# Transformer layer with three attention branches and routed experts

A Trainium2 kernel in raw Bass, and a series of changes to it. Each change is traced through the code, then its result is given.

The kernel runs one layer for 256 prompt tokens and 32 sample tokens: norms, projections, three attention branches with caches, gates, an output projection and a router that picks 4 of 32 experts. Each engine has its own instruction stream, and semaphores order them; `link` makes an engine wait for the result of the instruction it is given. Expert work goes in blocks of 64 rows: 32 blocks always run, and up to 18 overflow blocks run under `If(b < n_blk)`. In a block the tensor engine gathers tokens through `sel` and multiplies them by the weight slices that the sync engine loads into `ring`, while the scalar engine copies `bank(5)` to `y_sb` and stores it in `y_dram`. At the end pool gathers the rows named by `r_idx`, and the vector engine adds them to `x_v` with the weights in `r_gate`.

## The inputs

The reference program's inputs, by name, type and shape:

~~~text
x_prompt: float32 [1, 256, 1024]
x_sample: float32 [8, 4, 1024]
cache_swa_k: float32 [1, 8, 128, 2, 64]
cache_swa_v: float32 [1, 8, 128, 2, 64]
cache_dil_k: float32 [1, 8, 2048, 4, 64]
cache_dil_v: float32 [1, 8, 2048, 4, 64]
cache_mem_k: float32 [1, 8, 256, 4, 64]
cache_mem_v: float32 [1, 8, 256, 4, 64]
mem_prompt: float32 [1, 256, 1024]
norm_attn: float32 [1, 1024]
norm_mem: float32 [1, 1024]
w_in: float32 [1, 1024, 5376]
w_mem_kv: float32 [1, 1024, 512]
sinks: float32 [1, 8]
w_br_a: float32 [1, 512, 1024]
w_br_b: float32 [1, 256, 1024]
w_br_c: float32 [1, 256, 1024]
w_out: float32 [1, 1024, 1024]
norm_ffn: float32 [1, 1024]
w_router: float32 [1, 1024, 32]
b_router: float32 [1, 32]
w_gate_up: float32 [1, 32, 1024, 2048]
b_gate_up: float32 [1, 32, 2048]
w_down: float32 [1, 32, 1024, 1024]
b_down: float32 [1, 32, 1024]
norm_final: float32 [1024]
~~~

## The kernel

This version passes the check below. Parts that the changes do not touch are left out, as marked.

~~~python
from contextlib import ExitStack
import numpy as np
import concourse.bass as bass
from concourse import mybir
F32 = mybir.dt.float32
BF16 = mybir.dt.bfloat16
I32 = mybir.dt.int32
U32 = mybir.dt.uint32
ALU = mybir.AluOpType
ACT = mybir.ActivationFunctionType
AX = mybir.AxisListType
P = 128
D = 1024
KC = D // P
SEQ = 256
NB_S, NQ_S = 8, 4
NS = NB_S * NQ_S
PAST = 2048
HD = 64
NTOK = [P, P, NS]
TOK0 = [0, P, 2 * P]
TT = SEQ + NS
WIN_A = 128
GROUPS = ((128, 1), (512, 4), (2048, 16))
NE = 32
TOPK = 4
BT = 64
NOV = (TT * TOPK) // BT
NBLK = NE + NOV
EPS = 1e-5
LIMIT = 7.0
ALPHA = 1.702
QSCALE = HD ** -0.5
NEG = -1e30
LB, LA, LM = 2048, 128, 256
NKR = 7
GATE0 = 2304
NSM_B = 512 + 512 + 128 + 3 * NS
NSM_A = LA + NS
def constants():
    cols, at = [], {}
    def put(name, a):
        a = np.asarray(a, np.float32).reshape(P, -1)
        at[name] = (sum(c.shape[1] for c in cols), a.shape[1])
        cols.append(a)
# ... lines 46 to 83 left out
CONST_AT = constants()[1]
NCONST = sum(n for _, n in CONST_AT.values())
def build(nc, d):
    es = ExitStack()
    with es:
        def sb(name, cols, dt=F32):
            return es.enter_context(nc.sbuf_tensor(name, [P, cols], dt))[:, :]
        def sem(name):
            return es.enter_context(nc.semaphore(name))
        SLOT = 2048
# ... lines 94 to 109 left out
        small = sb("small", 8 + 2 + NE)
        def const(name, n=P):
            a, w = CONST_AT[name]
            return cst[0:n, a:a + w]
# ... lines 114 to 118 left out
        qw = aux[:, 4256:7136].rearrange("p (u r c n) -> p u r c n", u=2, r=2, c=12)
        qn = aux[:, 7136:7904].rearrange("p (r c n) -> p r c n", r=2, c=12)
        gate_area = ring[:, 8 * SLOT:12 * SLOT]
        gT = gate_area[:, 0:24 * TT].rearrange("p (m t) -> p m t", t=TT)
# ... lines 123 to 144 left out
        rt = qT
        sel = cring[:, 0:192].rearrange("p (t s) -> p t s", s=BT)
        g_min, g_sig, u_clip, act = [cring[:, 192 + 512 * n:704 + 512 * n] for n in range(4)]
        xTe = cring[:, 2240:2752].rearrange("p (k s) -> p k s", s=BT)
        aTe = cring[:, 2752:3264].rearrange("p (q m) -> p q m", m=P)
        y_sb = cring[:, 3264:3776]
# ... lines 151 to 154 left out
        ps = es.enter_context(nc.psum_tensor("ps", [P, 8 * 512], F32))
        def bank(i, n=1):
            return ps[:, i * 512:(i + n) * 512]
        y_dram = nc.dram_tensor("expert_rows", (NBLK * BT, D), F32, kind="Internal").ap()
        names = """x_in mem_in cst_in small_in late_in wblk0_in wblk1_in kc0_in kc1_in
        out_dma copy_dma v_self a_self p_self sumsq root rstd hn_done tr_done tr_evicted proj_done
        proj_evicted rope_done gate_done gate_evicted gates_ready
        scores_done stat_ready exp_done p_ready pt_done pt_evicted pv_done o_evicted
        qw_ready kt_done ktv_evicted kta_evicted s_scores_b s_scores_done s_stat s_exp s_p_ready s_pt_done s_pt_evicted
        s_pv_done s_o_evicted br_done merged wout_done x2_done rt_done rt_evicted rank_lhs rank_done
        nov_done ov_done tables bias_raw_in bias_hi bias_ready
        sel_ready gath_done xt_ready gu_done g_ready sig_ready act_ready at_done at_evicted
        y_done y_evicted y_stored slices_used selb_ready
        gain_in zero_rows rows_ready gath_in comb fin_done idx_ready""".split()
        S = {n: sem(n) for n in names}
        slice_in = [sem(f"slice{k}_in") for k in range(12)]
        block = es.enter_context(nc.Block())
        W_QKV, W_MEM, W_GATE, W_BR, W_OUT = range(5), 5, range(6, 12), (12, 13), (14, 15)
        wblk_dmas = [4 if i in W_BR else 1 for i in range(16)]
        def wblk_ready(eng, i):
            eng.wait_ge(S[f"wblk{i % 2}_in"], 16 * sum(wblk_dmas[i % 2:i + 1:2]))
        def wait_wblk_used(eng, i):
            if i <= W_MEM:
                eng.wait_ge(S["proj_done"], min(3 * i + 3, 17))
            elif i in W_GATE:
                eng.wait_ge(S["gate_done"], 4 * (i - 5))
            elif i in W_BR:
                eng.wait_ge(S["br_done"], 4 * (i - 11))
            else:
                eng.wait_ge(S["wout_done"], 3 * (i - 13))
# ... lines 185 to 187 left out
        NU = len(units)
        C_HEADS = (0, 2, 1, 3)
        def unit_shape(u):
            t, br, _ = units[u]
            nk = 2 * P if br == "c" or t == 1 else P
            return (3 if br == "b" else 4), nk
        def unit_probs(u):
            n, nk = unit_shape(u)
            return probs[:, (u % 2) * 1024:(u % 2) * 1024 + n * nk].rearrange("p (n k) -> p n k", k=nk)
        def unit_psum(u):
            n, nk = unit_shape(u)
            return bank(2 * (u % 2), 2)[:, 0:n * nk].rearrange("p (n k) -> p n k", k=nk)
        def st(u, kind, n=4):
            return stat[:, 12 * u + 4 * kind:12 * u + 4 * kind + n]
        norm_st = stat[:, 180:204]
        s_st = stat[:, 204:256]
        def head_pair(src, t, pair):
            return src[0:NTOK[t], t, pair * P:(pair + 1) * P]
# ... lines 206 to 214 left out
        TR_H, TR_Q = 10, 13
# ... lines 216 to 224 left out
        def tr_bank(g):
            return bank(6 + g % 2) if g < TR_H else bank(g % 2)
        def tr_view(g):
            pieces, dst, _ = tr_groups[g]
            n = pieces[0].shape[0]
            return tr_bank(g)[:, 0:len(pieces) * n].rearrange("p (c n) -> p c n", n=n)
        def cache_b(s):
            return s[:, 0:NKR * 256].rearrange("p (r n) -> p r n", n=256)
        def cache_a(s):
            return s[:, 1792:1920]
        def cache_c(s):
            return s[:, 1920:2432].rearrange("p (r n) -> p r n", n=256)
        def kt_group(s, gi):
            cb, cc = cache_b(s), cache_c(s)
            return [
                ([cb[:, r, 0:P] for r in range(4)], 0),
                ([cb[:, r, P:2 * P] for r in range(4)], 1024),
                ([cb[:, r, 0:P] for r in range(4, 7)] + [cache_a(s)], 512),
                ([cb[:, r, P:2 * P] for r in range(4, 7)], 1536),
                ([cc[:, r, m * P:(m + 1) * P] for m in range(2) for r in range(2)], 1920),
            ][gi]
        SP = bank(0, 4)
        SC_B = SP[:, 0:NSM_B]
        SC_C = SP[:, NSM_B:NSM_B + LM]
        SC_A = SP[:, 1536:1536 + 2 * NSM_A].rearrange("p (v n) -> p v n", n=NSM_A)
        PR_B = s_probs[:, 0:NSM_B]
        PR_C = s_probs[:, NSM_B:NSM_B + LM]
        PR_A = s_probs[:, NSM_B + LM:NSM_B + LM + 2 * NSM_A].rearrange("p (v n) -> p v n", n=NSM_A)
        SO = bank(6)
        SO_A = SO[:, 0:256].rearrange("p (v j t) -> p v j t", v=2, j=4)
        SO_B = SO[:, 256:384].rearrange("p (m r t) -> p m r t", m=2, r=2)
        SO_C = SO[:, 384:512].rearrange("p (m r t) -> p m r t", m=2, r=2)
        def area(a, *shape):
            n = int(np.prod(shape))
            v = rt[:, a:a + n]
            if len(shape) == 2:
                return v.rearrange("p (a b) -> p a b", b=shape[1])
            if len(shape) == 3:
                return v.rearrange("p (a b c) -> p a b c", b=shape[1], c=shape[2])
            return v
# ... lines 265 to 289 left out
        SMALL_IN = 16 * 14
        KV_OUT = 16 * 10
        GATES_FIRST = 4
        GATES_AFTER_BATCH = (0, 2, 4, 6)
        def evict_kt(eng, b, gi, copy, done):
            g = 5 * b + gi
            eng.wait_ge(S["kt_done"], g + 1)
            if b >= 1:
                eng.wait_ge(S["s_scores_b"], b)
            pieces, at = kt_group(cslot[b % 2], gi)
            n = len(pieces) * P
            copy(kTs[:, at:at + n], bank(4 + g % 2)[:, 0:n]).then_inc(S[done], 1)
        @block.sync
        def _(sp):
# ... lines 304 to 308 left out
            def load_wblk(i):
# ... lines 310 to 327 left out
                else:
                    n = slice(512 * (i - 14), 512 * (i - 13))
                    sp.dma_start(dst, w_out[:, :, n]).then_inc(s, 16)
            copies = [(x, b) for x in ("k", "v") for b in range(NB_S)]
            def copy_cache():
                if copies:
                    x, b = copies.pop(0)
                    n = (LB - NQ_S) * 256
                    src = d[f"cache_dil_{x}"][0, b].rearrange("r h n -> (r h n)")[NQ_S * 256:]
                    dst = d[f"dil_{x}_s"][0, b].rearrange("r h n -> (r h n)")[0:n]
                    sp.dma_start(dst.rearrange("(a n) -> a n", a=64), src.rearrange("(a n) -> a n", a=64)) \
                        .then_inc(S["copy_dma"], 16)
            for i in range(16):
                load_wblk(i)
                if i >= 4:
                    copy_cache()
                    if i % 4 == 3:
                        copy_cache()
            while copies:
                copy_cache()
            for x in "kv":
                n = (LA - NQ_S) * 128
                src = d[f"cache_swa_{x}"][0].rearrange("b r h n -> b (r h n)")[:, NQ_S * 128:]
                dst = d[f"swa_{x}_s"][0].rearrange("b r h n -> b (r h n)")[:, 0:n]
                sp.dma_start(dst.rearrange("b (a n) -> b a n", a=16), src.rearrange("b (a n) -> b a n", a=16)) \
                    .then_inc(S["copy_dma"], 16)
            def load_slice(k, e):
                dst = ring[:, k * SLOT:(k + 1) * SLOT]
                if k < 8:
                    src = d["w_gate_up"][0, e, k * P:(k + 1) * P, :]
                else:
                    src = d["w_down"][0, e, (k - 8) * 2 * P:(k - 7) * 2 * P, :].rearrange("(c p) n -> p c n", p=P)
                    dst = dst.rearrange("p (c n) -> p c n", c=2)
                return sp.dma_start(dst, src)
# ... lines 362 to 370 left out
            def load_dyn(k, e):
                dst = ring[:, k * SLOT:(k + 1) * SLOT]
                if k < 8:
                    src = d["w_gate_up"][0][bass.ds(e, 1), k * P:(k + 1) * P, :].rearrange("o p n -> (o p) n")
                else:
                    src = d["w_down"][0][bass.ds(e, 1), (k - 8) * 2 * P:(k - 7) * 2 * P, :] \
                        .rearrange("o (c p) n -> (o p) c n", p=P)
                    dst = dst.rearrange("p (c n) -> p c n", c=2)
                return sp.dma_start(dst, src)
            def slice_free(k, b):
                if k < 11:
                    sp.wait_ge(S["slices_used"], 11 * b + (k - 10))
                else:
                    sp.wait_ge(S["y_done"], b)
# ... lines 385 to 388 left out
            sp.wait_ge(S["tables"], 1)
            n_blk = sp.value_load(r_tab[0:1, NOV:NOV + 1], min_val=NE, max_val=NBLK)
            with sp.Fori(NE, NBLK) as b:
                with sp.If(b < n_blk):
# ... lines 393 to 398 left out
        def _(pool):
            chain = [0]
            def link(ins):
                chain[0] += 1
                ins.then_inc(S["p_self"], 1)
                pool.wait_ge(S["p_self"], chain[0])
            pool.dma_start(mem_tok, d["mem_prompt"][0].rearrange("(t p) n -> p t n", p=P)).then_inc(S["mem_in"], 16)
            n_small = 0
            for dst, src in [(gain_v[:, 0, :], d["norm_attn"][0].rearrange("(k p) -> p k", p=P)),
                             (gain_v[:, 1, :], d["norm_mem"][0].rearrange("(k p) -> p k", p=P)),
                             (gain_v[:, 2, :], d["norm_ffn"][0].rearrange("(k p) -> p k", p=P)),
                             (sink_p, d["sinks"].to_broadcast([P, 8])),
                             (b_rt, d["b_router"].to_broadcast([P, NE]))]:
                pool.dma_start(dst, src, allow_slow_non_contiguous=True).then_inc(S["small_in"], 16)
                n_small += 1
            for j in range(4):
                for v in range(2):
                    pool.dma_start(sink_s[32 * j:32 * j + 32, v:v + 1],
                                   d["sinks"][:, 4 * v + j:4 * v + j + 1].to_broadcast([32, 1]),
                                   allow_slow_non_contiguous=True).then_inc(S["small_in"], 16)
                    n_small += 1
            pool.dma_start(wrt_v, d["w_router"][0].rearrange("(k p) e -> p k e", p=P)).then_inc(S["small_in"], 16)
            n_small += 1
            assert 16 * n_small == SMALL_IN
            pool.memset(aux[:, 4256:7904], 0.0).then_inc(S["p_self"], 1)
            chain[0] += 1
            pool.wait_ge(S["p_self"], chain[0])
            pool.dma_start(y_dram[NE * BT:, :].rearrange("(r p) n -> p r n", p=P),
                           aux[:, 4256:4256 + D].unsqueeze(1).to_broadcast([P, NOV * BT // P, D])) \
                .then_inc(S["zero_rows"], 16)
            pool.wait_ge(S["zero_rows"], 16)
            def load_cache(i):
                x, b = "kv"[i // NB_S], i % NB_S
                s, sm = cslot[i % 2], S[f"kc{i % 2}_in"]
                if 2 <= i < NB_S + 2:
                    pool.wait_ge(S["kt_done"], 5 * (i - 1))
                elif i >= NB_S + 2:
                    pool.wait_ge(S["s_pv_done"], i - 1 - NB_S)
                src = d[f"cache_dil_{x}"][0, b].rearrange("r h n -> r (h n)")
                cb = cache_b(s)
                pool.dma_start(cb[:, 0:4, :], src[1536:2048].rearrange("(r p) n -> p r n", p=P)).then_inc(sm, 16)
                far = src[0:1536].rearrange("(r q s) n -> r q s n", r=3, s=16)
                for r in range(3):
                    pool.dma_start(cb[:, 4 + r, :], far[r, :, 0:4, :]).then_inc(sm, 16)
                pool.dma_start(cache_a(s), d[f"cache_swa_{x}"][0, b].rearrange("r h n -> r (h n)")).then_inc(sm, 16)
                pool.dma_start(cache_c(s), d[f"cache_mem_{x}"][0, b].rearrange("(r p) h n -> p r (h n)", p=P)).then_inc(sm, 16)
# ... lines 445 to 460 left out
            for i in range(NB_S, 2 * NB_S):
                load_cache(i)
            pool.wait_ge(S["s_scores_done"], 1)
            pool.dma_start(bias_raw[:, 0:2048], d["b_gate_up"][0]).then_inc(S["bias_raw_in"], 16)
            pool.dma_start(bias_raw[:, 2048:3072], d["b_down"][0]).then_inc(S["bias_raw_in"], 16)
            pool.wait_ge(S["idx_ready"], 1)
            n_blk = pool.value_load(r_tab[0:1, NOV:NOV + 1], min_val=NE, max_val=NBLK)
            pool.dma_start(g_final, d["norm_final"].unsqueeze(0).to_broadcast([P, D])).then_inc(S["gain_in"], 16)
            pool.wait_ge(S["y_stored"], 32 * n_blk)
            pool.tensor_tensor(r_idxf, r_idxf, const("ones")[:, 0:3 * TOPK], ALU.subtract).then_inc(S["rows_ready"], 1)
            pool.wait_ge(S["rows_ready"], 1)
            pool.tensor_copy(r_idx, r_idxf).then_inc(S["rows_ready"], 1)
            pool.wait_ge(S["rows_ready"], 2)
            for j in range(3 * TOPK):
                t = j // TOPK
                n = NTOK[t]
                pool.indirect_dma_start(
                    out=ring[0:n, j * D:(j + 1) * D], out_offset=None, in_=y_dram[:, :],
                    in_offset=bass.IndirectOffsetOnAxis(ap=r_idx[0:n, j:j + 1], axis=0),
                ).then_inc(S["gath_in"], 16)
                pool.wait_ge(S["gath_in"], 16 * (j + 1))
        @block.scalar
        def _(act_e):
            chain = [0]
            def link(ins):
                chain[0] += 1
                ins.then_inc(S["a_self"], 1)
                act_e.wait_ge(S["a_self"], chain[0])
            def sumsq_and_scale(src, dst, n_rows, col, junk):
                act_e.activation(junk, src, ACT.Square, accum_out=norm_st[0:n_rows, col:col + 1]).then_inc(S["sumsq"], 1)
            tiles = [(x_v, h_v, t, NTOK[t]) for t in range(3)] + [(mem_tok, mem_tok, t, P) for t in range(2)]
            act_e.wait_ge(S["x_in"], 32)
            act_e.wait_ge(S["v_self"], 1)
            for n, (src, dst, t, rows) in enumerate(tiles):
                if n == 3:
                    act_e.wait_ge(S["mem_in"], 16)
                junk = h_v if n < 3 else memT.rearrange("p k t -> p (k t)").rearrange("p (t n) -> p t n", n=D)
                sumsq_and_scale(src[0:rows, t, :], None, rows, n, junk[0:rows, t, :])
            act_e.wait_ge(S["rstd"], 1)
            act_e.wait_ge(S["sumsq"], 5)
            link(act_e.activation(norm_st[:, 8:13], norm_st[:, 8:13], ACT.Sqrt))
            act_e.sem_inc(S["root"], 1)
# ... lines 503 to 548 left out
            gate_n = [0]
            def evict_gate():
                m = gate_n[0]
                gate_n[0] += 1
                act_e.wait_ge(S["gate_done"], m + 1)
                act_e.activation(gT[:, m, :], bank(7)[:, 0:TT], ACT.Copy).then_inc(S["gate_evicted"], 1)
# ... lines 555 to 570 left out
            def pt_view(u):
                t, br, h = units[u]
                n, nk = unit_shape(u)
                m = 1 if br == "b" else 4
                return bank(4, 2).rearrange("p (c x) -> p c x", x=512)[:, 0:nk // P, 0:m * P], \
                    pT.rearrange("p (c x) -> p c x", x=512)[:, 0:nk // P, 0:m * P]
            def evict_pt(u):
                act_e.wait_ge(S["pt_done"], u + 1)
                if u >= 1:
                    act_e.wait_ge(S["pv_done"], u)
                src, dst = pt_view(u)
                act_e.activation(dst, src, ACT.Copy).then_inc(S["pt_evicted"], 1)
# ... lines 583 to 598 left out
            for _ in range(GATES_FIRST):
                evict_gate()
            exps(0)
            for u in range(NU):
                if u + 1 < NU:
                    exps(u + 1)
                evict_gate()
                evict_pt(u)
                evict_o(u)
            for b in range(NB_S):
                for gi in range(5):
                    g = 5 * b + gi
                    if g % 2 == 0:
                        continue
                    evict_kt(act_e, b, gi, lambda o, i: act_e.activation(o, i, ACT.Copy), "kta_evicted")
                if b in GATES_AFTER_BATCH:
                    evict_gate()
            evict_gate()
            evict_gate()
            act_e.wait_ge(S["s_stat"], 1)
            act_e.activation(PR_B, PR_B, ACT.Exp, bias=s_st[:, 0:1], accum_out=s_st[:, 4:5])
            for v in range(2):
                act_e.activation(PR_A[:, v, :], PR_A[:, v, :], ACT.Exp, bias=s_st[:, 2 + v:3 + v],
                                 accum_out=s_st[:, 6 + v:7 + v])
            act_e.activation(s_st[:, 8:10], s_st[:, 8:10], ACT.Exp)
            act_e.activation(PR_C, SC_C, ACT.Exp, bias=s_st[:, 1:2], accum_out=s_st[:, 5:6]).then_inc(S["s_exp"], 1)
            for g in range(4):
                act_e.wait_ge(S["s_pt_done"], g + 1)
                if g < 3:
                    n = 4 if g < 2 else 3
                    ins = act_e.activation(pT_s[:, 4 * g:4 * g + n, :],
                                           bank(4 + g % 2)[:, 0:n * P].rearrange("p (c q) -> p c q", q=P), ACT.Copy)
                else:
                    ins = act_e.activation(pT_n, bank(5)[0:NS, 0:3 * P].rearrange("p (c q) -> p c q", q=P), ACT.Copy)
                ins.then_inc(S["s_pt_evicted"], 1)
            act_e.wait_ge(S["gate_evicted"], 24)
            g3 = gT.rearrange("p (r m) t -> p m r t", r=3)
            for m in range(8):
                act_e.activation(g3[:, m], g3[:, m], ACT.Sigmoid).then_inc(S["gates_ready"], 1)
            for t in range(3):
                act_e.wait_ge(S["x2_done"], t + 1)
                if t == 0:
                    act_e.wait_ge(S["merged"], 8)
                    act_e.wait_ge(S["br_done"], 8)
                sumsq_and_scale(x_v[0:NTOK[t], t, :], None, NTOK[t], t, h_v[0:NTOK[t], t, :])
# ... lines 644 to 654 left out
            def act_block(b):
# ... lines 656 to 661 left out
                act_e.wait_ge(S["y_stored"], 32 * b)
                act_e.activation(y_sb, bank(5), ACT.Copy).then_inc(S["y_evicted"], 1)
                act_e.wait_ge(S["y_evicted"], b + 1)
                for h in range(2):
                    act_e.dma_start(y_dram[bass.ds(b * BT, BT), h * 512:(h + 1) * 512],
                                    y_sb[64 * h:64 * h + 64, :]).then_inc(S["y_stored"], 16)
            with act_e.Fori(0, NE) as b:
                act_block(b)
            act_e.wait_ge(S["tables"], 1)
            n_blk = act_e.value_load(r_tab[0:1, NOV:NOV + 1], min_val=NE, max_val=NBLK)
            with act_e.Fori(NE, NBLK) as b:
                with act_e.If(b < n_blk):
                    act_block(b)
            for t in range(3):
                act_e.wait_ge(S["comb"], 4 * t + 4)
                r = NTOK[t]
                sumsq_and_scale(x_v[0:r, t, :], None, r, t, ring[0:r, (4 * t) * D:(4 * t + 1) * D])
# ... lines 679 to 681 left out
            act_e.sem_inc(S["root"], 1)
            act_e.wait_ge(S["fin_done"], 2)
            act_e.dma_start(d["y_p"][0].rearrange("(t p) n -> p t n", p=P), x_v[:, 0:2, :]).then_inc(S["out_dma"], 16)
            act_e.wait_ge(S["fin_done"], 3)
            act_e.dma_start(d["y_s"].rearrange("b i n -> (b i) n"), x_v[0:NS, 2, :]).then_inc(S["out_dma"], 16)
            act_e.wait_ge(S["out_dma"], KV_OUT + 32)
        @block.tensor
        def _(pe):
            def transposes(g):
                pieces, _, _ = tr_groups[g]
                v = tr_view(g)
                for j, src in enumerate(pieces):
                    n = src.shape[0]
                    ins = pe.transpose(v[:, j, :], src, ident[0:n, 0:n])
                ins.then_inc(S["tr_done"], 1)
# ... lines 697 to 723 left out
            def gate_tile():
                m = gate_n[0]
                gate_n[0] += 1
                blk = 6 + m // 4
                if m % 4 == 0:
                    wblk_ready(pe, blk)
                if m >= 1:
                    pe.wait_ge(S["gate_evicted"], m)
                for k in range(KC):
                    ins = pe.matmul(bank(7)[:, 0:TT], wblk[blk % 2][:, k, (m % 4) * P:(m % 4 + 1) * P],
                                    hT_v[:, k, :], start=(k == 0), stop=(k == KC - 1))
                ins.then_inc(S["gate_done"], 1)
# ... lines 736 to 766 left out
            def p_transposes(u):
                t, br, h = units[u]
                n, nk = unit_shape(u)
                pr = unit_probs(u)
                pe.wait_ge(S["p_ready"], u + 1)
                if u >= 1:
                    pe.wait_ge(S["pt_evicted"], u)
                for c in range(nk // P):
                    for j in range(1 if br == "b" else 4):
                        ins = pe.transpose(bank(4 + c)[:, j * P:(j + 1) * P], pr[:, j, c * P:(c + 1) * P], ident)
                ins.then_inc(S["pt_done"], 1)
# ... lines 778 to 829 left out
                def add(out, lhs, rhs, start):
                    return pe.matmul(out, lhs, rhs, start=start, stop=last, skip_group_check=True)
# ... lines 832 to 932 left out
            for t in range(3):
                for k in range(KC):
                    ins = pe.matmul(bank(0)[0:NTOK[t], t * NE:(t + 1) * NE], hT_v[:, k, TOK0[t]:TOK0[t] + NTOK[t]],
                                    wrt_v[:, k, :], start=(k == 0), stop=(k == KC - 1))
                ins.then_inc(S["rt_done"], 1)
            pe.wait_ge(S["rank_lhs"], 2)
            for t in range(3):
                for t2 in range(t + 1):
                    ins = pe.matmul(bank(1)[:, t * NE:(t + 1) * NE], const("tri") if t2 == t else const("ones"),
                                    r_mask[:, t2, :], start=(t2 == 0), stop=(t2 == t))
            for t in range(3):
                ins = pe.matmul(bank(1)[0:NE, 128:129], r_mask[:, t, :], const("ones")[:, 0:1],
                                start=(t == 0), stop=(t == 2))
            ins.then_inc(S["rank_done"], 1)
            pe.wait_ge(S["rank_lhs"], 3)
            pe.matmul(bank(2)[:, 0:NE], r_novT[0:NE, :], const("tri", NE)[:, 0:NE], start=True, stop=True)
            pe.matmul(bank(2)[:, NE:2 * NE], r_novT[0:NE, :], const("tri_incl", NE)[:, 0:NE],
                      start=True, stop=True).then_inc(S["ov_done"], 1)
            def gather(b):
                pe.wait_ge(S["sel_ready"], b + 1)
                for c in range(KC):
                    for t in range(3):
                        n = NTOK[t]
                        ins = pe.matmul(bank(6)[:, c * BT:(c + 1) * BT], h_v[0:n, t, c * P:(c + 1) * P],
                                        sel[0:n, t, :], start=(t == 0), stop=(t == 2))
                ins.then_inc(S["gath_done"], 1)
            def pe_block(b):
# ... lines 960 to 968 left out
                    for u in range(2):
                        for h in range(2):
                            a = k * SLOT + u * D + h * 512
                            ins = pe.matmul(bank(u)[64 * h:64 * h + 64, :], xTe[:, k, :], ring[:, a:a + 512],
                                            start=False, stop=(k == KC - 1), skip_group_check=True)
                    if k < KC - 1:
                        ins.then_inc(S["slices_used"], 1)
                    else:
                        ins.then_inc(S["gu_done"], 1)
                pe.wait_ge(S["y_evicted"], b)
                for h in range(2):
                    ins = pe.matmul(bank(5)[64 * h:64 * h + 64, :], sel_b[:, :],
                                    bias3[0:96, 2 * D + h * 512:2 * D + (h + 1) * 512], start=True, stop=False,
                                    skip_group_check=True)
                ins.then_inc(S["slices_used"], 1)
                gather(b + 1)
                pe.wait_ge(S["act_ready"], b + 1)
                for q in range(4):
                    ins = pe.transpose(bank(4)[:, q * P:(q + 1) * P], act[:, q * P:(q + 1) * P], ident)
# ... lines 988 to 1001 left out
            pe.wait_ge(S["tables"], 1)
            n_blk = pe.value_load(r_tab[0:1, NOV:NOV + 1], min_val=NE, max_val=NBLK)
            with pe.Fori(NE, NBLK) as b:
                with pe.If(b < n_blk):
                    pe_block(b)
        @block.vector
        def _(v):
            chain = [0]
            def link(ins):
                chain[0] += 1
                ins.then_inc(S["v_self"], 1)
                v.wait_ge(S["v_self"], chain[0])
            def inverse_roots(n, step, n_sumsq):
                ms, root, inv = norm_st[:, 0:n], norm_st[:, 8:8 + n], norm_st[:, 16:16 + n]
# ... lines 1016 to 1028 left out
            def evict_tr(g, seq):
                pieces, dst, gain = tr_groups[g]
                v.wait_ge(S["tr_done"], seq + 1)
                src = tr_view(g)
                if gain is None:
                    ins = v.tensor_copy(dst, src)
                else:
                    ins = v.tensor_tensor(dst, src, gain.unsqueeze(2).to_broadcast(list(src.shape)), ALU.mult)
                ins.then_inc(S["tr_evicted"], 1)
# ... lines 1038 to 1042 left out
            for t in range(3):
# ... lines 1044 to 1047 left out
                for src, nh in ((q_tok[0:r, t, 0:1280], 20), (kv[0:r, t, 0:384], 6)):
                    hv = src.rearrange("p (h n) -> p h n", n=HD)
                    x1, x2 = hv[:, :, 0:8], hv[:, :, 8:16]
                    T = [tmp[0:r, n * 160:n * 160 + nh * 8].rearrange("p (h n) -> p h n", n=8) for n in range(4)]
# ... lines 1052 to 1084 left out
            def unit_norm(u):
# ... lines 1086 to 1097 left out
                link(v.reciprocal(st(u, 2), st(u, 1)))
                v.tensor_tensor(pr, pr, st(u, 2).unsqueeze(2).to_broadcast([P, 4, nk]), ALU.mult).then_inc(S["p_ready"], 1)
            unit_stats(0)
            for u in range(NU):
# ... lines 1102 to 1130 left out
            v.tensor_scalar(PR_C, PR_C, s_st[:, 13:14], None, ALU.mult)
            link(v.tensor_tensor(PR_A, PR_A, s_st[:, 14:16].unsqueeze(2).to_broadcast([P, 2, NSM_A]), ALU.mult))
            v.sem_inc(S["s_p_ready"], 1)
            v.wait_ge(S["s_pv_done"], NB_S)
# ... lines 1135 to 1144 left out
            for part in range(3):
                dst = bias3[32 * part:32 * part + 32, :]
                link(v.tensor_copy(dst, bias_raw))
                if part < 2:
                    link(v.tensor_tensor(bias_raw, bias_raw, dst, ALU.subtract))
            v.sem_inc(S["bias_ready"], 1)
            for dt in range(8):
# ... lines 1152 to 1168 left out
            for g in range(6):
                pieces, dst, _ = tr_groups[g]
                v.wait_ge(S["tr_done"], TR_H + TR_Q + g + 1)
                src = tr_view(g)
                c = 4 * (g % 2)
                v.tensor_tensor(dst, src, gain_v[:, 2, c:c + 4].unsqueeze(2).to_broadcast(list(src.shape)), ALU.mult) \
                    .then_inc(S["tr_evicted"], 1)
            link(v.memset(rt[:, 0:96], 0.0))
            for t in range(3):
                r = NTOK[t]
                v.wait_ge(S["rt_done"], 3)
                ins = v.tensor_tensor(r_lg[0:r, t, :], bank(0)[0:r, t * NE:(t + 1) * NE], b_rt[0:r, :], ALU.add)
            link(ins)
            for t in range(3):
                link(v.max(r_mx[:, t, :], r_lg[:, t, :]))
                link(v.max_index(r_ix[:, t, :], r_mx[:, t, :], r_lg[:, t, :]))
            link(v.tensor_tensor(r_d4, r_mx[:, :, 0:4], r_mx[:, :, 0:1].to_broadcast([P, 3, 4]), ALU.subtract))
            v.sem_inc(S["rank_lhs"], 1)
            link(v.tensor_copy(r_ixf, r_ix))
            link(v.tensor_copy(r_sum.unsqueeze(1).rearrange("p a b -> p (a b)"), const("valid")))
            link(v.tensor_copy(r_gate, r_ixf[:, :, 0:4]))
            ix12 = r_gate.rearrange("p t j -> p (t j)")
            link(v.tensor_tensor(r_oh, const("iota_e").unsqueeze(1).to_broadcast([P, 12, NE]),
                                 ix12.unsqueeze(2).to_broadcast([P, 12, NE]), ALU.is_equal))
            link(v.tensor_reduce(r_mask, r_oh.rearrange("p (t j) e -> p t e j", j=4), AX.X, ALU.add))
            link(v.tensor_tensor(r_mask, r_mask, const("valid").unsqueeze(2).to_broadcast([P, 3, NE]), ALU.mult))
            v.sem_inc(S["rank_lhs"], 1)
            v.wait_ge(S["nov_done"], 1)
            link(v.tensor_reduce(r_sum, r_d4, AX.X, ALU.add))
            link(v.reciprocal(r_sum, r_sum))
            link(v.tensor_tensor(r_gate, r_d4, r_sum.unsqueeze(2).to_broadcast([P, 3, 4]), ALU.mult))
            v.wait_ge(S["rank_done"], 1)
            link(v.tensor_copy(r_rank.rearrange("p t e -> p (t e)"), bank(1)[:, 0:96]))
            cnt = r_cnt[0:NE, 0:1]
            link(v.tensor_copy(cnt, bank(1)[0:NE, 128:129]))
            nov = r_cnt[0:NE, 1:2]
            link(v.tensor_scalar(nov, cnt, float(BT), None, ALU.is_gt))
            for m in range(2, (TT + BT - 1) // BT):
                link(v.tensor_scalar(r_cnt[0:NE, 2:3], cnt, float(BT * m), None, ALU.is_gt))
                link(v.tensor_tensor(nov, nov, r_cnt[0:NE, 2:3], ALU.add))
            link(v.tensor_scalar(r_novT[0:NE, :], const("ones", NE), nov, None, ALU.mult))
            v.sem_inc(S["rank_lhs"], 1)
            v.wait_ge(S["ov_done"], 1)
            link(v.tensor_copy(r_ovs, bank(2)[:, 0:NE]))
            link(v.tensor_copy(r_ove, bank(2)[:, NE:2 * NE]))
            link(v.tensor_scalar(r_base, r_ovs, float(BT), float(BT * (NE - 1) + 1), ALU.mult, ALU.add))
            link(v.tensor_tensor(r_base, r_base, const("e_base"), ALU.subtract))
            link(v.tensor_scalar(r_ge, r_rank, float(BT), None, ALU.is_ge))
            link(v.tensor_tensor(r_ge, r_ge, r_base.unsqueeze(1).to_broadcast([P, 3, NE]), ALU.mult))
            link(v.tensor_tensor(r_ge, r_ge, r_rank, ALU.add))
            link(v.tensor_tensor(r_ge, r_ge, const("e_base").unsqueeze(1).to_broadcast([P, 3, NE]), ALU.add))
            link(v.tensor_tensor(r_g1, r_ge, r_mask, ALU.mult))
            bcnt, ecur, ecur2 = ecols[:, 0:1], ecols[:, 1:2], ecols[:, 2:3]
            brow = ecols[:, 3:4]
            vt = ecols[:, 4:7]
            cmp_e = bsel[0]
            link(v.memset(bcnt, 0.0))
            link(v.memset(brow, 0.0))
            link(v.tensor_scalar(r_ove, r_ove, float(NE), None, ALU.add))
            PREP = 7
            def prepare(wait_own, done_before):
                wait_own(v.tensor_scalar(sel_d, r_g1.rearrange("p t e -> p (t e)"), brow, 0.0, ALU.subtract, ALU.max))
                wait_own(v.scalar_tensor_tensor(sel_d, sel_d, float(BT), sel_d, ALU.is_le, ALU.mult))
                wait_own(v.tensor_reduce(vt, sel_d.rearrange("p (t e) -> p t e", e=NE), AX.X, ALU.add))
                v.tensor_tensor(sel, const("iota_slot").unsqueeze(1).to_broadcast([P, 3, BT]),
                                vt.unsqueeze(2).to_broadcast([P, 3, BT]), ALU.is_equal).then_inc(S["sel_ready"], 1)
                wait_own(v.tensor_scalar(brow, brow, float(BT), None, ALU.add))
            def bias_rows(wait_own):
                wait_own(v.tensor_scalar(cmp_e, r_ove, bcnt, None, ALU.is_le))
                wait_own(v.tensor_reduce(ecur, cmp_e, AX.X, ALU.add))
                wait_own(v.scalar_tensor_tensor(ecur2, bcnt, float(NE), bcnt, ALU.is_lt, ALU.mult))
                wait_own(v.tensor_tensor(ecur, ecur, ecur2, ALU.add))
                wait_own(v.tensor_scalar(bcnt, bcnt, 1.0, None, ALU.add))
                v.tensor_scalar(sel_b[:, :], const("kmod", 96), ecur[0:96, :], None, ALU.is_equal) \
                    .then_inc(S["selb_ready"], 1)
            prepare(link, None)
            link(v.tensor_tensor(r_cmp[0:1], r_ove[0:1, :].unsqueeze(1).to_broadcast([1, NOV, NE]),
                                 const("iota_ov", 1).unsqueeze(2).to_broadcast([1, NOV, NE]), ALU.subtract))
            link(v.tensor_scalar(r_cmp[0:1], r_cmp[0:1], float(NE), None, ALU.is_le))
            link(v.tensor_reduce(r_exp[0:1, :], r_cmp[0:1], AX.X, ALU.add))
            link(v.tensor_scalar(r_exp[0:1, :], r_exp[0:1, :], float(NE - 1), None, ALU.min))
            link(v.tensor_copy(r_tab[0:1, 0:NOV], r_exp[0:1, :]))
            link(v.tensor_copy(r_tab[0:1, NOV:NOV + 1], r_ove[0:1, NE - 1:NE]))
            g4 = r_tmp.rearrange("p (t j) e -> p t j e", j=4)
            for t in range(3):
                link(v.tensor_tensor(g4[:, t], r_oh.rearrange("p (t j) e -> p t j e", j=4)[:, t],
                                     r_g1[:, t, :].unsqueeze(1).to_broadcast([P, 4, NE]), ALU.mult))
            link(v.tensor_reduce(r_idxf, r_tmp, AX.X, ALU.add))
            link(v.tensor_scalar(r_idxf, r_idxf, 1.0, None, ALU.max))
            v.sem_inc(S["tables"], 1)
            v.sem_inc(S["idx_ready"], 1)
            v.wait_ge(S["gath_done"], 1)
            gain_x = gain_v[:, 2, :].unsqueeze(2).to_broadcast([P, KC, BT])
            xps = bank(6)[:, :].rearrange("p (k s) -> p k s", s=BT)
            v.tensor_tensor(xTe, xps, gain_x, ALU.mult).then_inc(S["xt_ready"], 1)
            bias_rows(link)
            base = chain[0]
            per_block = 3 + 1 + 4 + 1 + 2
            def v_block(b):
                seen = [0]
                def own(ins):
                    seen[0] += 1
                    ins.then_inc(S["v_self"], 1)
                    v.wait_ge(S["v_self"], b * per_block + (base + seen[0]))
                v.wait_ge(S["gath_done"], b + 1)
                prepare(own, None)
                v.wait_ge(S["gu_done"], b + 1)
                v.tensor_scalar(g_min, bank(0), LIMIT, None, ALU.min).then_inc(S["g_ready"], 1)
                own(v.tensor_scalar(u_clip, bank(1), LIMIT, -LIMIT, ALU.min, ALU.max))
                v.wait_ge(S["g_ready"], b + 1)
                own(v.scalar_tensor_tensor(u_clip, u_clip, 1.0, g_min, ALU.add, ALU.mult))
# ... lines 1280 to 1286 left out
            with v.Fori(0, NE) as b:
                v_block(b)
            n_blk = v.value_load(r_tab[0:1, NOV:NOV + 1], min_val=NE, max_val=NBLK)
            with v.Fori(NE, NBLK) as b:
                with v.If(b < n_blk):
                    v_block(b)
            for j in range(3 * TOPK):
                t = j // TOPK
                r = NTOK[t]
                v.wait_ge(S["gath_in"], 16 * (j + 1))
                if j % TOPK:
                    v.wait_ge(S["comb"], j)
                v.scalar_tensor_tensor(x_v[0:r, t, :], ring[0:r, j * D:(j + 1) * D],
                                       r_gate[0:r, t, j % TOPK:j % TOPK + 1], x_v[0:r, t, :],
                                       ALU.mult, ALU.add).then_inc(S["comb"], 1)
            tail = [0]
            def tail_link(ins):
                tail[0] += 1
                ins.then_inc(S["late_in"], 1)
                v.wait_ge(S["late_in"], tail[0])
# ... lines 1307 to 1316 left out
            tail_link(v.tensor_tensor(inv, inv, root, ALU.mult))
            v.wait_ge(S["gain_in"], 16)
            for t in range(3):
                r = NTOK[t]
                v.scalar_tensor_tensor(x_v[0:r, t, :], x_v[0:r, t, :], inv[0:r, t:t + 1], g_final[0:r, :],
                                       ALU.mult, ALU.mult).then_inc(S["fin_done"], 1)
_INS = ['x_prompt', 'x_sample', 'cache_swa_k', 'cache_swa_v', 'cache_dil_k', 'cache_dil_v', 'cache_mem_k',
        'cache_mem_v', 'mem_prompt', 'norm_attn', 'norm_mem', 'w_in', 'w_mem_kv', 'sinks', 'w_br_a', 'w_br_b',
        'w_br_c', 'w_out', 'norm_ffn', 'w_router', 'b_router', 'w_gate_up', 'b_gate_up', 'w_down', 'b_down',
        'norm_final']
_OUTS = [('y_p', (1, SEQ, D)), ('y_s', (NB_S, NQ_S, D)),
# ... lines 1328 to 1332 left out
def kernel(**inputs):
# ... lines 1334 to 1337 left out
    for name in _INS:
        a = np.ascontiguousarray(inputs[name])
        arrays["in_" + name] = a
        d[name] = nc.dram_tensor("in_" + name, a.shape, mybir.dt.from_np(a.dtype), kind="ExternalInput").ap()
    table, _ = constants()
    arrays["in_consts"] = table
    d["consts"] = nc.dram_tensor("in_consts", table.shape, F32, kind="ExternalInput").ap()
    for name, shape in _OUTS:
        d[name] = nc.dram_tensor("out_" + name, shape, F32, kind="ExternalOutput").ap()
# ... lines 1347 to 1350 left out
~~~

## The check

Each version is built for the chip and then run in the instruction-level simulator with its race detector on. The run must end, and the outputs must be finite and agree with the reference within bounds. A version can fail by a data race (a PSUM bank conflict among them), a semaphore race, a deadlock, NaN or inf, wrong values, a read of memory that it has not written, or a refusal by the build. The simulator fills memory that was never written with NaN and refuses most reads of bytes that still belong to an earlier tile.

## Change 1, to the kernel above

~~~diff
--- before.py
+++ after.py
@@ -1176,7 +1176,7 @@
             link(v.memset(rt[:, 0:96], 0.0))
             for t in range(3):
                 r = NTOK[t]
-                v.wait_ge(S["rt_done"], 3)
+                v.wait_ge(S["rt_done"], t + 1)
                 ins = v.tensor_tensor(r_lg[0:r, t, :], bank(0)[0:r, t * NE:(t + 1) * NE], b_rt[0:r, :], ALU.add)
             link(ins)
             for t in range(3):
~~~

The change makes the vector engine wait for `rt_done` at `t + 1` instead of 3 before it reads token tile `t` of the router logits. Two things are to be checked: whether each vector read of `bank(0)` is kept apart from the tensor engine's writes to that bank, and whether `rt_done` at `t + 1` means that all `KC` matmuls of tile `t` have finished.

`bank(0)` is columns 0 to 511 of `ps`, one 2 KiB bank. The router matmuls write its columns 0 to 31, 32 to 63 and 64 to 95 for t = 0, 1 and 2, with eight matmuls per tile and `rt_done` on the eighth. In the tensor engine's stream the first matmul of tile 1 follows directly on the last of tile 0. At t = 0 the vector engine now passes at `rt_done` 1 and reads columns 0 to 31 on 128 partitions, while 16 matmuls into the same bank remain. Those of tile 1 also write all 128 partitions. The Trainium skill's page "PSUM — Partial Sum Buffer" forbids two engines in one bank and 32-partition quadrant at the same time, even on disjoint columns. The read and the writes of tile 1 are not ordered.

For the count, the skill's page "TensorE: Matmul & The Clock Gate" states that matmuls complete in program order. `rt_done` at t + 1 therefore does mean that all eight matmuls of tile `t` are done. That makes the values of the tile complete, but it leaves the bank in use, so the first read already conflicts.

Verdict: it fails with a data race.

Result: the version failed with a data race.

~~~text
PsumBankConflict: PSUM bank conflict (core 0): DVE READ(ps) and the earlier PE WRITE(ps) both use PSUM bank 0, partitions 0-31, and nothing orders them: the earlier instruction is PE instruction #1276 and engine DVE is only synchronized with PE instructions through #1268. Two engines may not access one 2048-byte PSUM bank within the same 32-partition quadrant at the same time, reads included and whether or not their bytes overlap (here partitions 0-127 on PE and 0-127 on DVE): the bank is one single-ported RAM per partition and the hardware does not arbitrate. On trn2 the NEFF runs to completion and NRT reports TRAINIUM_NC_ERROR_TYPE_PSUM_COLLISION (NRT_EXEC_COMPLETED_WITH_ERR, code 1004), a colliding read can return corrupted data and a colliding Activation or DVE write is mostly dropped; measured for every pairing of a PE write, an Activation read or write and a DVE read or write in one block, clean across quadrants and across banks. Order the two with a semaphore wait, or put them on different banks. (neuron-cc's scheduler fences such pairs, in a pass concourse does not run; Tile serializes the accesses to each PSUM bank.)
[cut]
~~~

## Change 2, to the kernel above

~~~diff
--- before.py
+++ after.py
@@ -975,7 +975,6 @@
                         ins.then_inc(S["slices_used"], 1)
                     else:
                         ins.then_inc(S["gu_done"], 1)
-                pe.wait_ge(S["y_evicted"], b)
                 for h in range(2):
                     ins = pe.matmul(bank(5)[64 * h:64 * h + 64, :], sel_b[:, :],
                                     bias3[0:96, 2 * D + h * 512:2 * D + (h + 1) * 512], start=True, stop=False,
~~~

The change removes the tensor engine's wait on `y_evicted` in `pe_block`, ahead of the bias matmuls that start `bank(5)`. Two things are to be checked: whether the previous block's copy of `bank(5)` into `y_sb` has finished before those matmuls write the bank, and whether `sel_b` and `bias3` hold the current block's values when the matmuls read them.

In `act_block` the scalar engine copies all 128 partitions of `bank(5)` to `y_sb`, and this copy carries `y_evicted`. The copy itself stands behind `act_e.wait_ge(S["y_stored"], 32 * b)`, so it can be held up by the two store DMAs of the block before. The removed line made `pe_block(b)` wait for `b` copies, those of blocks 0 to b - 1. Now the tensor engine runs the gate and up matmuls of block `b`, which write banks 0 and 1, and goes on to the bias matmul for `h` = 0. That one writes partitions 0 to 63 of `bank(5)` with `start=True`. The wait on `act_ready` comes only after it. From block 1 on, this write and the preceding block's copy are unordered in the same bank and quadrants, which the Trainium skill's PSUM page names as a collision.

`sel_b` is written in `bias_rows` by an instruction that carries `selb_ready`, and `bias3` is filled once, ahead of `bias_ready`. `y_evicted` counts neither, so the deleted wait does not bear on these operands. The fault lies in `bank(5)`: the old rows can be overwritten while they are being copied.

Verdict: it fails with a data race.

Result: the version failed with a data race.

~~~text
PsumBankConflict: PSUM bank conflict (core 0): PE WRITE(ps) and the earlier Activation READ(ps) both use PSUM bank 5, partitions 0-31, and nothing orders them: the earlier instruction is Activation instruction #185 and engine PE is only synchronized with Activation instructions through #184. Two engines may not access one 2048-byte PSUM bank within the same 32-partition quadrant at the same time, reads included and whether or not their bytes overlap (here partitions 0-127 on Activation and 0-63 on PE): the bank is one single-ported RAM per partition and the hardware does not arbitrate. On trn2 the NEFF runs to completion and NRT reports TRAINIUM_NC_ERROR_TYPE_PSUM_COLLISION (NRT_EXEC_COMPLETED_WITH_ERR, code 1004), a colliding read can return corrupted data and a colliding Activation or DVE write is mostly dropped; measured for every pairing of a PE write, an Activation read or write and a DVE read or write in one block, clean across quadrants and across banks. Order the two with a semaphore wait, or put them on different banks. (neuron-cc's scheduler fences such pairs, in a pass concourse does not run; Tile serializes the accesses to each PSUM bank.)
[cut]
~~~

## Change 3, to the kernel above

This one passes the check and is taken as given; a later change starts from it.

~~~diff
--- before.py
+++ after.py
@@ -165,7 +165,7 @@
         nov_done ov_done tables bias_raw_in bias_hi bias_ready
         sel_ready gath_done xt_ready gu_done g_ready sig_ready act_ready at_done at_evicted
         y_done y_evicted y_stored slices_used selb_ready
-        gain_in zero_rows rows_ready gath_in comb fin_done idx_ready""".split()
+        gain_in zero_rows gath_in comb fin_done idx_ready""".split()
         S = {n: sem(n) for n in names}
         slice_in = [sem(f"slice{k}_in") for k in range(12)]
         block = es.enter_context(nc.Block())
@@ -423,10 +423,6 @@
             pool.memset(aux[:, 4256:7904], 0.0).then_inc(S["p_self"], 1)
             chain[0] += 1
             pool.wait_ge(S["p_self"], chain[0])
-            pool.dma_start(y_dram[NE * BT:, :].rearrange("(r p) n -> p r n", p=P),
-                           aux[:, 4256:4256 + D].unsqueeze(1).to_broadcast([P, NOV * BT // P, D])) \
-                .then_inc(S["zero_rows"], 16)
-            pool.wait_ge(S["zero_rows"], 16)
             def load_cache(i):
                 x, b = "kv"[i // NB_S], i % NB_S
                 s, sm = cslot[i % 2], S[f"kc{i % 2}_in"]
@@ -467,10 +463,6 @@
             n_blk = pool.value_load(r_tab[0:1, NOV:NOV + 1], min_val=NE, max_val=NBLK)
             pool.dma_start(g_final, d["norm_final"].unsqueeze(0).to_broadcast([P, D])).then_inc(S["gain_in"], 16)
             pool.wait_ge(S["y_stored"], 32 * n_blk)
-            pool.tensor_tensor(r_idxf, r_idxf, const("ones")[:, 0:3 * TOPK], ALU.subtract).then_inc(S["rows_ready"], 1)
-            pool.wait_ge(S["rows_ready"], 1)
-            pool.tensor_copy(r_idx, r_idxf).then_inc(S["rows_ready"], 1)
-            pool.wait_ge(S["rows_ready"], 2)
             for j in range(3 * TOPK):
                 t = j // TOPK
                 n = NTOK[t]
@@ -1238,9 +1230,9 @@
                 wait_own(v.tensor_reduce(ecur, cmp_e, AX.X, ALU.add))
                 wait_own(v.scalar_tensor_tensor(ecur2, bcnt, float(NE), bcnt, ALU.is_lt, ALU.mult))
                 wait_own(v.tensor_tensor(ecur, ecur, ecur2, ALU.add))
-                wait_own(v.tensor_scalar(bcnt, bcnt, 1.0, None, ALU.add))
                 v.tensor_scalar(sel_b[:, :], const("kmod", 96), ecur[0:96, :], None, ALU.is_equal) \
                     .then_inc(S["selb_ready"], 1)
+                wait_own(v.tensor_scalar(bcnt, bcnt, 1.0, None, ALU.add))
             prepare(link, None)
             link(v.tensor_tensor(r_cmp[0:1], r_ove[0:1, :].unsqueeze(1).to_broadcast([1, NOV, NE]),
                                  const("iota_ov", 1).unsqueeze(2).to_broadcast([1, NOV, NE]), ALU.subtract))
@@ -1254,7 +1246,8 @@
                 link(v.tensor_tensor(g4[:, t], r_oh.rearrange("p (t j) e -> p t j e", j=4)[:, t],
                                      r_g1[:, t, :].unsqueeze(1).to_broadcast([P, 4, NE]), ALU.mult))
             link(v.tensor_reduce(r_idxf, r_tmp, AX.X, ALU.add))
-            link(v.tensor_scalar(r_idxf, r_idxf, 1.0, None, ALU.max))
+            link(v.tensor_scalar(r_idxf, r_idxf, -1.0, 0.0, ALU.add, ALU.max))
+            link(v.tensor_copy(r_idx, r_idxf))
             v.sem_inc(S["tables"], 1)
             v.sem_inc(S["idx_ready"], 1)
             v.wait_ge(S["gath_done"], 1)
~~~

## Change 4, on top of change 3

~~~diff
--- before.py
+++ after.py
@@ -165,7 +165,7 @@
         nov_done ov_done tables bias_raw_in bias_hi bias_ready
         sel_ready gath_done xt_ready gu_done g_ready sig_ready act_ready at_done at_evicted
         y_done y_evicted y_stored slices_used selb_ready
-        gain_in zero_rows gath_in comb fin_done idx_ready""".split()
+        gain_in gath_in comb fin_done idx_ready""".split()
         S = {n: sem(n) for n in names}
         slice_in = [sem(f"slice{k}_in") for k in range(12)]
         block = es.enter_context(nc.Block())
@@ -343,8 +343,6 @@
                     copy_cache()
                     if i % 4 == 3:
                         copy_cache()
-            while copies:
-                copy_cache()
             for x in "kv":
                 n = (LA - NQ_S) * 128
                 src = d[f"cache_swa_{x}"][0].rearrange("b r h n -> b (r h n)")[:, NQ_S * 128:]
@@ -482,7 +480,6 @@
                 act_e.activation(junk, src, ACT.Square, accum_out=norm_st[0:n_rows, col:col + 1]).then_inc(S["sumsq"], 1)
             tiles = [(x_v, h_v, t, NTOK[t]) for t in range(3)] + [(mem_tok, mem_tok, t, P) for t in range(2)]
             act_e.wait_ge(S["x_in"], 32)
-            act_e.wait_ge(S["v_self"], 1)
             for n, (src, dst, t, rows) in enumerate(tiles):
                 if n == 3:
                     act_e.wait_ge(S["mem_in"], 16)
@@ -605,8 +602,6 @@
                     evict_kt(act_e, b, gi, lambda o, i: act_e.activation(o, i, ACT.Copy), "kta_evicted")
                 if b in GATES_AFTER_BATCH:
                     evict_gate()
-            evict_gate()
-            evict_gate()
             act_e.wait_ge(S["s_stat"], 1)
             act_e.activation(PR_B, PR_B, ACT.Exp, bias=s_st[:, 0:1], accum_out=s_st[:, 4:5])
             for v in range(2):
@@ -623,6 +618,8 @@
                 else:
                     ins = act_e.activation(pT_n, bank(5)[0:NS, 0:3 * P].rearrange("p (c q) -> p c q", q=P), ACT.Copy)
                 ins.then_inc(S["s_pt_evicted"], 1)
+            while gate_n[0] < 24:
+                evict_gate()
             act_e.wait_ge(S["gate_evicted"], 24)
             g3 = gT.rearrange("p (r m) t -> p m r t", r=3)
             for m in range(8):
@@ -967,7 +964,6 @@
                         ins.then_inc(S["slices_used"], 1)
                     else:
                         ins.then_inc(S["gu_done"], 1)
-                pe.wait_ge(S["y_evicted"], b)
                 for h in range(2):
                     ins = pe.matmul(bank(5)[64 * h:64 * h + 64, :], sel_b[:, :],
                                     bias3[0:96, 2 * D + h * 512:2 * D + (h + 1) * 512], start=True, stop=False,
@@ -1168,7 +1164,7 @@
             link(v.memset(rt[:, 0:96], 0.0))
             for t in range(3):
                 r = NTOK[t]
-                v.wait_ge(S["rt_done"], 3)
+                v.wait_ge(S["rt_done"], t + 1)
                 ins = v.tensor_tensor(r_lg[0:r, t, :], bank(0)[0:r, t * NE:(t + 1) * NE], b_rt[0:r, :], ALU.add)
             link(ins)
             for t in range(3):
~~~

The change removes `zero_rows`, the `while copies` loop and the `v_self` and `y_evicted` waits, moves the last `evict_gate` calls behind the `s_pt_evicted` copies, and waits for `rt_done` per tile. Two things are to be checked: whether the `load_wblk` loop issues every entry of `copies`, and whether `bank(5)` has been read into `y_sb` before the next `pe_block` overwrites it.

`copies` has 2 * 8 = 16 entries. The `load_wblk` loop calls `copy_cache` once for each i from 4 to 15, which is 12 calls, and again at i = 7, 11 and 15. That makes 15 pops, so ("v", 7) is left and batch 7 of `dil_v_s` lacks its bulk copy.

The scalar copy of `bank(5)` carries `y_evicted`, and the deleted wait was what held the bias matmuls of the next `pe_block` behind it. The copy and those writes are now unordered, and so are the `bank(0)` reads at `rt_done` t + 1 against the later router tiles. These are further faults.

The deleted `v_self` wait is met first, because it stood before the scalar engine's first `Square`. Column 2 of `norm_st` gets only 32 rows from the Squares, while `inverse_roots` takes `norm_st[:, 0:n]` on 128 partitions; the rest must be filled beforehand, and the vector instruction behind the first `v_self` increment, which stands in the lines left out, is what the deleted wait guarded. The first `Square` now waits only for `x_in` at 32 and writes column 0, whose bytes a fill of all of `norm_st` also writes. Two engines write `stat` in no order, which is a data race.

Verdict: it fails with a data race.

Result: the version failed with a data race.

~~~text
RaceCondition: Single-core race (core 0)
WRITE(stat) without proper synchronization with prior op WRITE(stat) which is DVE instruction #1, but this WRITE is only synchronized with DVE instructions through #0.
Prior Instruction I-2848 : DVE Memset out=[dt.float32@stat_set+180:[[256, 128], [1, 24]]] mode=Const constant=1065353216  update:S[v_self]++1
Current Instruction I-577 : ACT Activation wait:S[x_in]>=32 out=[dt.float32@h_tok_set:[[3072, 128], [1, 1024]], dt.float32@stat_set+180:[[256, 128], [1, 1]]] in=[dt.float32@x_tok_set:[[3072, 128], [1, 1024]], 0, 1, 0] func=ActivationFunctionType.Square  update:S[sumsq]++1
~~~

## Change 5, to the kernel above

~~~diff
--- before.py
+++ after.py
@@ -423,10 +423,6 @@
             pool.memset(aux[:, 4256:7904], 0.0).then_inc(S["p_self"], 1)
             chain[0] += 1
             pool.wait_ge(S["p_self"], chain[0])
-            pool.dma_start(y_dram[NE * BT:, :].rearrange("(r p) n -> p r n", p=P),
-                           aux[:, 4256:4256 + D].unsqueeze(1).to_broadcast([P, NOV * BT // P, D])) \
-                .then_inc(S["zero_rows"], 16)
-            pool.wait_ge(S["zero_rows"], 16)
             def load_cache(i):
                 x, b = "kv"[i // NB_S], i % NB_S
                 s, sm = cslot[i % 2], S[f"kc{i % 2}_in"]
~~~

The change removes the DMA that fills the `y_dram` rows from `NE * BT` on with zeros, together with the pool's wait on `zero_rows`. Two things are to be checked: whether every `y_dram` row that the gather reads through `r_idx` has been written by an expert block, and whether all later work on pool and other engines is ordered without that `zero_rows` wait.

The row numbers come from `r_g1`, which is one-based and is lowered by one on pool. A rank below 64 lies in the expert's own block, one of the 32 that `act_e.Fori(0, NE)` always runs. A rank from 64 up gives row 64 * (31 + ovs) + rank. The overflow count is the number of m from 1 to 4 with `cnt` above 64m, so such a row lies in blocks 32 + ovs to 31 + ove. `n_blk` is 32 plus the last expert's running total, so those blocks run too. Each block stores 64 rows in two DMAs of 512 columns, and pool waits for `32 * n_blk` before the gather. Only partitions 0 to `n` - 1 of `r_idx` are used, 32 of them in the last tile. Every row read has been written by a block.

The removed wait stood directly behind pool's own DMA, which depended only on pool's memset of `aux[:, 4256:7904]`. It therefore carried no progress of another engine. The memset keeps its `p_self` increment and pool's wait on it, so it is complete before `load_cache`. The DMA's read of `aux` and its write of `y_dram` are gone with the wait, so neither needs ordering any more.

Verdict: it passes the check.

Result: the version passed the check.
